# A change to a kernel

A Trainium2 kernel in Tile. Each change is traced through the code before it is run; then its result is given, and at the end why.

## The reference

~~~python
import math
import jax, jax.numpy as jnp
from jax import lax
import numpy as np
D_MODEL = 1024
BATCH = 1
SEQ = 512
DEPTH = 1
N_META = 16
BLOCK_Q = 128
RMS_EPS = 1e-6
MLA_HEADS = 16
MLA_Q_RANK = 256
MLA_KV_RANK = 128
MLA_NOPE_DIM = 64
MLA_ROPE_DIM = 32
MLA_V_DIM = 64
MLA_WIDTH = MLA_HEADS * MLA_V_DIM
MLA_SCALE = 1.0 / math.sqrt(MLA_NOPE_DIM + MLA_ROPE_DIM)
ROPE_THETA = 10000.0
FOX_HEADS = 16
FOX_HEAD_DIM = 64
FOX_WIDTH = FOX_HEADS * FOX_HEAD_DIM
FOX_SCALE = 1.0 / math.sqrt(FOX_HEAD_DIM)
IN_SPLITS = (MLA_Q_RANK, MLA_KV_RANK, MLA_ROPE_DIM, MLA_WIDTH,
             FOX_WIDTH, FOX_WIDTH, FOX_WIDTH, FOX_HEADS, FOX_WIDTH,
             D_MODEL, D_MODEL)
IN_WIDTH = sum(IN_SPLITS)
kernel_name = 'hybrid_mla_fox_gated_merge'
def rmsnorm(x, g):
    xf = x.astype(jnp.float32)
    y = xf * lax.rsqrt(jnp.mean(xf * xf, axis=-1, keepdims=True) + RMS_EPS)
    return (y * g.astype(jnp.float32)).astype(x.dtype)
def rope(x, pos):
    half = x.shape[-1] // 2
    inv_freq = ROPE_THETA ** (-jnp.arange(half, dtype=jnp.float32) / half)
    ang = pos.astype(jnp.float32)[:, None] * inv_freq[None, :]
    cos, sin = jnp.cos(ang), jnp.sin(ang)
    x1 = x[..., :half].astype(jnp.float32)
    x2 = x[..., half:].astype(jnp.float32)
    return jnp.concatenate([x1 * cos - x2 * sin, x1 * sin + x2 * cos], axis=-1).astype(x.dtype)
def causal_block_attention(q, k, v, scale, cum=None):
    B, H, L, _ = q.shape
    n_real = L - N_META
    nb = n_real // BLOCK_Q
    key_pos = jnp.arange(L)
    def attend(qb, qpos, cq=None):
        s = jnp.einsum('bhqd,bhkd->bhqk', qb, k, preferred_element_type=jnp.float32) * scale
        if cq is not None:
            s = s + (cq[..., :, None] - cum[:, :, None, :])
        s = jnp.where(key_pos[None, :] <= qpos[:, None], s, -jnp.inf)
        p = jax.nn.softmax(s, axis=-1)
        return jnp.einsum('bhqk,bhkd->bhqd', p.astype(v.dtype), v)
    out_meta = attend(q[:, :, :N_META], key_pos[:N_META],
                      None if cum is None else cum[:, :, :N_META])
    def to_blocks(a):
        a = a[:, :, N_META:]
        a = a.reshape((B, H, nb, BLOCK_Q) + a.shape[3:])
        return jnp.moveaxis(a, 2, 0)
    xs = (to_blocks(q), key_pos[N_META:].reshape(nb, BLOCK_Q))
    if cum is not None:
        xs = xs + (to_blocks(cum),)
    out_real = lax.map(lambda args: attend(*args), xs)
    out_real = jnp.moveaxis(out_real, 0, 2).reshape(B, H, n_real, v.shape[-1])
    return jnp.concatenate([out_meta, out_real], axis=2)
def setup_inputs(seed: int = 0) -> dict:
    key = jax.random.key(seed)
    ks = jax.random.split(key, 13)
    f32 = jnp.float32
    def gain(k, n):
        return 1.0 + 0.1 * jax.random.normal(k, (DEPTH, n), f32)
    def dense(k, fan_in, fan_out):
        return jax.random.normal(k, (DEPTH, fan_in, fan_out), f32) * fan_in ** -0.5
    return {
        'x': jax.random.normal(ks[0], (BATCH, SEQ, D_MODEL), f32),
        'meta_tokens': jax.random.normal(ks[1], (N_META, D_MODEL), f32),
        'pre_norm_g': gain(ks[2], D_MODEL),
        'w_in': dense(ks[3], D_MODEL, IN_WIDTH),
        'fox_forget_b': jax.random.uniform(ks[4], (DEPTH, FOX_HEADS), f32, 1.0, 4.0),
        'mla_q_norm_g': gain(ks[5], MLA_Q_RANK),
        'mla_kv_norm_g': gain(ks[6], MLA_KV_RANK),
        'w_uq': dense(ks[7], MLA_Q_RANK, MLA_HEADS * (MLA_NOPE_DIM + MLA_ROPE_DIM)),
        'w_ukv': dense(ks[8], MLA_KV_RANK, MLA_HEADS * (MLA_NOPE_DIM + MLA_V_DIM)),
        'w_br_mla': dense(ks[9], MLA_WIDTH, D_MODEL),
        'w_br_fox': dense(ks[10], FOX_WIDTH, D_MODEL),
        'w_out': dense(ks[11], D_MODEL, D_MODEL),
        'post_norm_g': gain(ks[12], D_MODEL),
    }
def reference(x, meta_tokens, pre_norm_g, w_in, fox_forget_b, mla_q_norm_g, mla_kv_norm_g,
              w_uq, w_ukv, w_br_mla, w_br_fox, w_out, post_norm_g):
    B, S, D = x.shape
    L = S + N_META
    pos = jnp.arange(L)
    h = jnp.concatenate([jnp.broadcast_to(meta_tokens[None].astype(x.dtype), (B, N_META, D)), x], axis=1)
    split_idx = np.cumsum(IN_SPLITS)[:-1].tolist()
    def fox_heads(t):
        return t.reshape(B, L, FOX_HEADS, FOX_HEAD_DIM).transpose(0, 2, 1, 3)
    for l in range(DEPTH):
        u = rmsnorm(h, pre_norm_g[l])
        proj = u @ w_in[l]
        (cq, ckv, k_pe_raw, z_mla, fq, fk, fv, f_logit, z_fox, gate_a, gate_b) = jnp.split(proj, split_idx, axis=-1)
        q = (rmsnorm(cq, mla_q_norm_g[l]) @ w_uq[l]).reshape(B, L, MLA_HEADS, MLA_NOPE_DIM + MLA_ROPE_DIM).transpose(0, 2, 1, 3)
        kv = (rmsnorm(ckv, mla_kv_norm_g[l]) @ w_ukv[l]).reshape(B, L, MLA_HEADS, MLA_NOPE_DIM + MLA_V_DIM).transpose(0, 2, 1, 3)
        q_nope, q_pe = q[..., :MLA_NOPE_DIM], q[..., MLA_NOPE_DIM:]
        k_nope, v_mla = kv[..., :MLA_NOPE_DIM], kv[..., MLA_NOPE_DIM:]
        k_pe = rope(k_pe_raw, pos)[:, None]
        q_m = jnp.concatenate([q_nope, rope(q_pe, pos)], axis=-1)
        k_m = jnp.concatenate([k_nope, jnp.broadcast_to(k_pe, (B, MLA_HEADS, L, MLA_ROPE_DIM))], axis=-1)
        o_mla = causal_block_attention(q_m, k_m, v_mla, MLA_SCALE)
        o_mla = o_mla.transpose(0, 2, 1, 3).reshape(B, L, MLA_WIDTH)
        y_mla = (o_mla * jax.nn.silu(z_mla)) @ w_br_mla[l]
        log_f = jax.nn.log_sigmoid((f_logit + fox_forget_b[l]).astype(jnp.float32)).transpose(0, 2, 1)
        cum = jnp.cumsum(log_f, axis=-1)
        o_fox = causal_block_attention(fox_heads(fq), fox_heads(fk), fox_heads(fv), FOX_SCALE, cum)
        o_fox = o_fox.transpose(0, 2, 1, 3).reshape(B, L, FOX_WIDTH)
        y_fox = (o_fox * jax.nn.silu(z_fox)) @ w_br_fox[l]
        mixed = (jax.nn.sigmoid(gate_a) * y_mla + jax.nn.sigmoid(gate_b) * y_fox) @ w_out[l]
        h = h + rmsnorm(mixed, post_norm_g[l])
    return h[:, N_META:]
_drawn_inputs = setup_inputs
def setup_inputs(seed=0):
    import zlib
    import numpy as np
    out = dict(_drawn_inputs(seed))
    spreads = {}
    factors = {}
    for name, (base, spread) in spreads.items():
        noise = np.random.default_rng([zlib.crc32(name.encode()), seed]).standard_normal(out[name].shape)
        drawn = base * np.exp(spread * noise) if base else spread * noise
        out[name] = __import__('jax').numpy.asarray(drawn.astype(out[name].dtype))
    for name, factor in factors.items():
        out[name] = (out[name] * factor).astype(out[name].dtype)
    return out
~~~

## The kernel

This version passes the check below. Parts that the changes do not touch are left out, as marked.

~~~python
import math
from contextlib import ExitStack, nullcontext
import numpy as np
import concourse.bass as bass
import concourse.tile as tile
from concourse import mybir
from concourse.masks import make_identity
from concourse._compat import with_exitstack
F32 = mybir.dt.float32
F32R = mybir.dt.float32r
F16 = mybir.dt.float16
BF16 = mybir.dt.bfloat16
I32 = mybir.dt.int32
AF = mybir.ActivationFunctionType
ALU = mybir.AluOpType
AX = mybir.AxisListType
PSUM = bass.MemoryType.PSUM
DRAM = bass.MemoryType.DRAM
D = 1024
S = 512
META = 16
L = S + META
NH = 16
KD = D // 128
EPS = 1e-6
R_Q = 256
R_KV = 128
NOPE = 64
ROPE = 32
HD = 64
THETA = 10000.0
# ... lines 32 to 38 stand in the diff
SF_STEP = 272
PN_STEP = 5
# ... lines 41 to 46 stand in the diff
def block_kernel(ctx: ExitStack, tc: tile.TileContext, x, meta_tokens, pre_norm_g, w_in, fox_forget_b,
                 mla_q_norm_g, mla_kv_norm_g, w_uq, w_ukv, w_br_mla, w_br_fox, w_out, post_norm_g,
                 rope_tok, rope_pe, out):
# ... lines 50 to 52 left out
    win = w_in[0].rearrange("(k p) f -> p k f", p=128)
# ... lines 54 to 57 left out
    const = ctx.enter_context(tc.tile_pool(name="const", bufs=1))
    dram = ctx.enter_context(tc.tile_pool(name="dram", bufs=1, space=DRAM))
    ident = const.tile([128, 128], F32, tag="ident", name="ident")
    make_identity(nc, ident)
# ... lines 62 to 69 stand in the diff
    qpe_dram = dram.tile([NH, 2, 2, 16, S], F32, tag="qpedram", name="qpe_dram")
    wp = ctx.enter_context(tc.tile_pool(name="wp", bufs=3))
    UP = 16
    uid = [0]
    written, sums_out = [False], []
    behind, lead, exps, held, first, halved, lowered = [], [], [], [], [], {}, {}
    def dma(out, src, start=None):
        with tc.issue_after(sums_out[0]) if written[0] and sums_out else nullcontext():
            ins = (start or nc.sync.dma_start)(out=out, in_=src)
        if written[0]:
            tc.keep_in_program_order(ins)
        return ins.ins
    def mm(*a, **k):
        nc.tensor.matmul(*a, **k)
    def tps(*a):
# ... lines 85 to 94 stand in the diff
            dims = src.shape[1:]
            w = int(np.prod(dims))
            names = "abcd"[: len(dims)]
            pat = f"p ({' '.join(names)}) -> p {' '.join(names)}"
            rv = raw[:, n : n + w].rearrange(pat, **{c: d for c, d in zip(names, dims)})
            dma(rv, src)
            parts.append((n, w))
            n += w
        return u, raw, parts, n
    low = [nc.gpsimd]
    def room_of(u, up=0):
        w = wp.tile([128, 2112], F32R, tag="w", name=f"w{u}")
        return [w[:, o + up : o + up + 1024] for o in (0, 1024)]
    def wsplit(ld, up=0):
        u, raw, parts, n = ld
        wh, wl = room_of(u, up)
        with tc.issue_after(behind[0]) if behind else nullcontext(), tc.high_priority(offset=first[0]) if first else nullcontext():
# ... lines 112 to 117 left out
    def weights(srcs, wrap, up=0):
        st = {}
        def load():
            if "l" not in st:
                st["l"] = wload(srcs())
        def get():
            load()
# ... lines 125 to 130 stand in the diff
    def passes(ps, wh, wl, ah, al, nk, sl):
        n = 0
        for k in range(nk):
            for w, a in ((wh, ah), (wh, al), (wl, ah)):
                mm(ps, w(k), a(k)[:, sl], start=(n == 0), stop=(n == 3 * nk - 1))
                n += 1
    thp = ctx.enter_context(tc.tile_pool(name="thp", bufs=5, side="right"))
    cctx = ExitStack()
    cqk = cctx.enter_context(tc.tile_pool(name="cqk", bufs=1))
    cTh, cTl = (cqk.tile([128, 3, ROW + L - META], F32R, tag=n, name=n)[:, :, ROW - META :] for n in ("cTh", "cTl"))
    accp = ctx.enter_context(tc.tile_pool(name="accp", bufs=3, space=PSUM))
    def acc(name):
        return accp.tile([128, 512], F32, tag="acc", name=name)
    ths = {}
# ... lines 145 to 150 stand in the diff
            return True
        for i, sl in enumerate(sls):
            n = sl.stop - sl.start
            for k in range(nk):
                def fn(i=i, sl=sl, k=k, n=n):
                    if "b" not in st:
# ... lines 157 to 162 stand in the diff
                    (wh, wl), (ah, al) = st["w"], act(k)
                    for q, (w, a) in enumerate(((wh, ah), (wh, al), (wl, ah))):
                        mm(ps, w(k), a[:, sl], start=(k == 0 and q == 0), stop=(k == nk - 1 and q == 2))
                    if k == nk - 1:
                        done(i, ps)
                out.append((3 * n / 2.4, fn))
# ... lines 169 to 186 stand in the diff
    fctx = ExitStack()
    hlp = fctx.enter_context(tc.tile_pool(name="hlp", bufs=2))
    fx = fctx.enter_context(tc.tile_pool(name="fx", bufs=1))
# ... lines 190 to 196 stand in the diff
            hl = hls[key]
# ... lines 198 to 211 stand in the diff
        pa1 = ph.enter_context(tc.tile_pool(name="pa1", bufs=1))
        pal = lctx.enter_context(tc.tile_pool(name="pal", bufs=1, side="right"))
        ppt = ph.enter_context(tc.tile_pool(name="ppt", bufs=2, space=PSUM))
        pps = ph.enter_context(tc.tile_pool(name="pps", bufs=2, space=PSUM, side="right"))
# ... lines 216 to 230 left out
        g8 = pa1.tile([KD, 128], F32, tag="g8", name="g8")
        nc.sync.dma_start(g8, pre_norm_g[0].rearrange("(k p) -> k p", p=128))
        gcol = pa1.tile([128, KD], F32, tag="gcol", name="gcol")
# ... lines 234 to 250 left out
        gq = pa1.tile([128, R_Q + R_KV], F32, tag="gq", name="gq")
        nc.sync.dma_start(gq[:, 0:R_Q], mla_q_norm_g[0:1].broadcast_to([128, R_Q]))
        nc.sync.dma_start(gq[:, R_Q:], mla_kv_norm_g[0:1].broadcast_to([128, R_KV]))
        rt = pa1.tile([128, 5, 4, 16], F32, tag="rt", name="rt")
        nc.sync.dma_start(rt, rope_tok)
        fb = pa1.tile([NH, 1], F32, tag="fb", name="fb")
# ... lines 257 to 266 stand in the diff
            ht = hts[t]
            hn = hns[t] = pa.tile([128, D], F32, tag="hn", name=f"hn{t}", bufs=3)
            st1 = sts[t] = pa.tile([128, 16], F32, tag="st1", name=f"st1_{t}")
            if t == 0:
                for i, sl in enumerate(halves):
# ... lines 272 to 284 left out
        def turn(t, which=range(2)):
            rows = 128 if t < 4 else META
            for half in which:
                pt = acc(f"pt{t}_{half}").rearrange("p (a b) -> p a b", a=4) if t in (1, 4) else \
                    ppt.tile([128, 4, 128], F32, tag="pt", name=f"pt{t}_{half}")
                pts0[t, half] = pt
                for kk in range(4):
                    k = 4 * half + kk
                    tps(pt[:, kk, :rows], hns[t][:rows, 128 * k : 128 * k + 128], ident[:rows, :rows])
        def turned(t, lo, ks, pin):
# ... lines 295 to 303 stand in the diff
        def turned_all(t):
            rows, d0 = (128, META + 128 * t) if t < 4 else (META, 0)
            for half in range(2):
                um = pa.tile([128, 4, 16], F32, tag="um", name=f"um{t}_{half}")
                ks, ts = slice(4 * half, 4 * half + 4), slice(d0, d0 + rows)
                nc.vector.tensor_tensor(out=um, in0=pts0[t, half][:, :, :rows], op=ALU.mult,
# ... lines 310 to 315 stand in the diff
            if t not in psms:
                psms[t] = acc("psm4") if t == 4 else pps.tile([128, 512], F32, tag="psm", name=f"psm{t}")
            rows = 128 if t < 4 else META
            ts = slice(d0, d0 + rows)
            for k in ks:
# ... lines 321 to 324 left out
        def back(t):
            rows, d0, q0 = (128, META + 128 * t, 0) if t < 4 else (META, 0, R_Q)
            psm = psms[t]
            sm = pa.tile([128, NSM], F32, tag="sm", name=f"sm{t}")
            st2 = pa.tile([128, 16], F32, tag="st2", name=f"st2_{t}")
# ... lines 330 to 336 stand in the diff
                for cs in range(2):
                    nc.vector.tensor_tensor(out=tm[i][:rows, cs], in0=psm[:rows, k0 + 16 * i : k0 + 16 * i + 16],
                                            in1=rt[:rows, t, 2 * i + cs], op=ALU.mult)
# ... lines 340 to 346 stand in the diff
            return sm
        def latent(t, sm):
            rows, d0, q0 = (128, META + 128 * t, 0) if t < 4 else (META, 0, R_Q)
            k0 = R_Q + R_KV
            pc = pps.tile([128, 4, 128], F32, tag="pc", name=f"pc{t}", bufs=1)
# ... lines 352 to 364 left out
        pin = tc.keep_in_program_order
        free = lambda ins: ins
        spun = acc("spun")
        for _ in range(10):
            mm(spun, KP[1][:, 0:128], KP[1][:, 0:512], start=True, stop=True)
        gps = ppt.tile([128, 4, 128], F32, tag="pt", name="gps")
# ... lines 371 to 377 stand in the diff
        squares(1, pin)
        scaled(1, pin)
        for c in range(3):
            pin(small_hi(c, nc.gpsimd.tensor_copy))
        turned(0, 0, range(KD), pin)
# ... lines 383 to 388 left out
        pin(small_hi(3, nc.scalar.copy))
        small(0, (1,), range(2))
        small(0, (0, 1), range(2, 6))
        small(1, (0, 1), range(6))
        small(0, (0, 1), range(6, KD))
# ... lines 394 to 399 stand in the diff
        scaled(4, pin)
        squares(3, pin)
        scaled(3, pin)
        small(0, (2,))
        sms = {0: back(0)}
        turn(2)
        turn(4)
# ... lines 407 to 435 stand in the diff
        nc.scalar.activation(fa[:, 0], fa[:, 0], AF.Exp, scale=-1.0)
        nc.scalar.activation(fa[:, 0], fa[:, 0], AF.Ln, bias=1.0)
        nc.gpsimd.tensor_scalar(out=fa[:, 1], in0=fT, scalar1=-1.0 / SC_FOX, scalar2=0.0, op0=ALU.mult, op1=ALU.max)
        nc.vector.scalar_tensor_tensor(out=fa[:, 1], in0=fa[:, 0], scalar=1.0 / SC_FOX, in1=fa[:, 1], op0=ALU.mult, op1=ALU.add)
        run(qk[7:])
        with tc.issue_after(lowered[("k", 1, 0), 1]):
            nc.vector.tensor_tensor_scan(out=fa[:, 0], data0=fa[:, 1], data1=fa[:, 2], initial=0.0, op0=ALU.add,
                                         op1=ALU.add)
# ... lines 444 to 466 stand in the diff
            return lambda name: stp.tile([128, 512], F32, tag=tag, name=name)
        def ov_bank(name):
            return ovp.tile([128, 512], F32, tag="ov", name=name)
        def two(tag):
            return lambda name: bank(tag + name[-1])(name)
        keybank[0] = lambda name: bank("b0")(name) if name[-1] == "0" else acc(name)
        cb = [[thp.tile([128, L], F32, tag="th", name=f"cb{n}{h}") for h in range(2)] for n in "pm"]
# ... lines 474 to 479 left out
        ptt = ac.tile([128, 18, 512], F16, tag="pt", name="pt")
# ... lines 481 to 486 left out
        gT = []
# ... lines 488 to 493 left out
            def load():
                if not ld:
                    ld.append(wload([wuq[:, :, 192 * pr : 192 * pr + 192], wukv[:, 256 * pr : 256 * pr + 256]]))
# ... lines 497 to 517 left out
            def room():
                if g == 0:
                    return [ptt[:, 8 * n : 8 * n + 8].rearrange("p a b -> p (a b)").bitcast(F32).rearrange("p (c s) -> p c s", c=4)
                            for n in range(2)]
                return gT[0][:, 4:8], gT[1][:, 4:8]
# ... lines 523 to 565 left out
        def k_mla(pr):
            return unit(f"mk{pr}", lambda: by_k(mw[pr][2], 1), ckv_act, 1, ALLT, hl_done(("k", 0, pr), L, HALF), two("b"))
        vsc = {}
        def v_unit(br, pr):
            st = {}
            if br == 0:
# ... lines 572 to 578 stand in the diff
                    st["ps"] = ps
                sc = st["sc"]
                nc.vector.tensor_reduce(out=sc[:, i : i + 1], in_=ps, op=ALU.max, axis=AX.X, apply_absolute_value=True)
                if i == 0:
                    return
                nc.vector.tensor_scalar(out=sc[:, 2:3], in0=sc[:, 0:1], scalar1=sc[:, 1:2], scalar2=None, op0=ALU.max)
                nc.vector.tensor_single_scalar(out=sc[:, 2:3].bitcast(I32), in_=sc[:, 2:3].bitcast(I32),
                                               scalar=0x7F800000, op=ALU.bitwise_and)
# ... lines 587 to 593 stand in the diff
                parts = [(vh[:, 0, 64 : 64 + META], lead, vh[:, 0, 0:META])]
                for q, p in enumerate((st["ps"][:, META:], ps)):
                    p = p.rearrange("p (j c) -> p j c", c=128)
                    hi, lo = (vh[:, 4 * q + 1 : 4 * q + 5].rearrange("p (j l) c -> p j l c", l=2)[:, :, l] for l in range(2))
                    nc.scalar.activation(hi, p, AF.Copy, scale=sc[:, 3:4])
# ... lines 599 to 620 stand in the diff
            nm_ = f"{br}{pr}"
            q, k = hls["q", br, pr], hls["k", br, pr]
            def sets(h, b, c0, w):
                hs = slice(64 * h, 64 * h + 64)
                qs, ks = slice(128 * b, 128 * b + 128), slice(c0, c0 + w)
# ... lines 626 to 734 left out
            def values():
                po = ov_bank(f"ov{nm_}")
                ph = [po[64 * h : 64 * h + 64] for h in range(2)]
                for h in range(2):
                    mm(ph[h], vps[br][0:80, 0, 64 * h : 64 * h + 64], pts[h][0:80, 0], start=True, stop=False)
                for j in range(4):
                    for i, (v, p) in enumerate(((0, 0), (0, 1), (1, 0))):
# ... lines 742 to 748 stand in the diff
            written[0] = True
            for x in range(2):
                store0(x, a, b)
# ... lines 752 to 768 left out
        def feed(br, pr):
            q = (q_mla, q_fox)[br](pr)
            k = (k_mla, k_fox)[br](pr)
            v, vts[br, pr] = v_unit(br, pr)
# ... lines 773 to 780 stand in the diff
        g = gate_unit()
        opening = pe0 + v + [(0, in_order)] + g[:4]
        begun = g[4:]
        fills = []
        for si, (br, pr) in enumerate(stages):
# ... lines 786 to 791 left out
            elif not last:
                fill = vts[br, pr] + q + k[:KD] + v + k[KD:]
            else:
                g = gate_unit()
                fill = vts[br, pr] + g + gate_unit() + gate_unit()
            if si == 5:
                pe, rest1, _ = pe_unit(1)
# ... lines 799 to 805 stand in the diff
        for r in (64, 32, 96):
            nc.sync.dma_start(f32(KP[0][r : r + ROPE]), f32(KP[0][0:ROPE]))
# ... lines 808 to 815 stand in the diff
        behind.clear()
        late = []
        for si, (br, pr) in enumerate(stages):
            last = si + 1 == len(stages)
            sc, n0, n1, va = attention(br, pr)
            fill = fills[si]
# ... lines 822 to 838 left out
            else:
# ... lines 840 to 844 left out
                run(fill[3:5])
                if si == 1:
                    behind[:] = exps[:1]
                if si == 2:
                    behind.clear()
# ... lines 850 to 860 stand in the diff
                        fill[17][1].prep()
                if br:
                    behind[:] = [halved[("k", 1, pr), 1]]
                run(fill[11:12])
# ... lines 865 to 873 left out
                run(fill[12:])
            written[0] = False
            if si == 1:
                behind[:] = [halved[("k", 1, 1), 0]]
            late = [va]
# ... lines 879 to 884 stand in the diff
    with ExitStack() as mg:
        mg.enter_context(tc.manual_schedule(engines={mybir.EngineType.PE}))
        m1 = mg.enter_context(tc.tile_pool(name="m1", bufs=1, side="right"))
        mgg = ExitStack()
        m2 = mgg.enter_context(tc.tile_pool(name="m2", bufs=1))
        HK = KD // 2
        gh, gl = (m2.tile([128, KD, S], F32R, tag=n, name=n) for n in ("gh", "gl"))
        thx[0] = mgg.enter_context(tc.tile_pool(name="thx", bufs=2))
        sp = mgg.enter_context(tc.tile_pool(name="sp", bufs=5, space=PSUM))
        tb = [m1.tile([128, HK, 512], F32, tag=f"tb{n}", name=f"tb{n}") for n in range(4)]
# ... lines 895 to 902 stand in the diff
                split_lo(nc.vector, gl[:, k], gT[br][:, k], gh[:, k])
        def py(i, br):
            def get():
                return by_k(wunit([wbr[br][:, :, 128 * i : 128 * i + 128]])[0], KD)
            def done(_, ps):
# ... lines 908 to 929 left out
        lo_, up = slice(0, 256), slice(256, 512)
# ... lines 931 to 939 left out
        def pair_py(i, br):
# ... lines 941 to 944 left out
            X, Y, Z = (sp.tile([128, 512], F32, tag="s", name=f"{n}{i}{br}")[:, 0:256] for n in "xyz")
# ... lines 946 to 973 left out
            t2 = take(b11)
            prod(X, A11, w11, True, False)
            nc.scalar.copy(c11, X)
# ... lines 977 to 982 stand in the diff
            nc.scalar.copy(c12, X)
            w22 = take(b22)
# ... lines 985 to 994 left out
            closed[i] = gated(c21, th1, up, X, False).ins
        closed = {}
        pairs = [pair_py(i, 1) for i in range(HK)]
        with tc.issue_after(normed[0]):
            split_to(A11, g11)
# ... lines 1000 to 1023 stand in the diff
                    for half in range(2):
                        k0 = HK * q + 2 * half
                        nc.sync.dma_start(tb[n][:, 2 * half : 2 * half + 2], wout[:, k0 : k0 + 2, 512 * c : 512 * c + 512])
            with tc.issue_after(closed[i]):
                for n in ((), (0,), (1,), (2, 3))[i]:
                    for half in range(2):
# ... lines 1030 to 1038 stand in the diff
                    ssum(slice({4: 0, 5: 2, 7: 3}[n], {4: 2, 5: 3, 7: 4}[n]))
        nc.scalar.activation(eps_t[0:1, 0:1], ths[PAIRED[-1], 0][0:1, 0:1], AF.Square)
        nc.scalar.activation(eps_t[0:1, 0:1], eps_t[0:1, 0:1], AF.Sqrt)
# ... lines 1042 to 1047 left out
        jk = op5.tile([128, 512], F32, tag="po", name="jk")
# ... lines 1049 to 1065 left out
        pin = tc.keep_in_program_order
        def block(ps, a, t0, w, c, r, first, last, cs=slice(0, 512)):
# ... lines 1068 to 1080 left out
        def squares_of(src, t, n, w=512):
# ... lines 1082 to 1085 left out
        def scaled_g(t, sl, src=None):
# ... lines 1087 to 1094 left out
        X, Z = ([op5.tile([128, 512], F32, tag="po", name=f"{n}{r}") for r in range(2)] for n in "xz")
        Y = [acc(f"y{r}") for r in range(2)]
# ... lines 1097 to 1143 left out
    half = ROPE // 2
    inv = np.float32(THETA) ** (-np.arange(half, dtype=np.float32) / np.float32(half))
# ... lines 1146 to 1173 left out
~~~

## The check

Each version is built for the chip and then run in the instruction-level simulator with its race detector on. The run must end, and the outputs must be finite and agree with the reference within bounds. A version can fail by a data race, a semaphore race, a deadlock, NaN or inf, wrong values, a read of memory that it has not written, or a refusal by the build. The simulator fills memory that was never written with NaN and refuses most reads of bytes that still belong to an earlier tile. Tile gives a tile its slot at its first write; tiles of one tag take their slots in the order in which the code first writes them, while other ready work may be reordered; a deadlock over slots is found when the kernel is built.

## Change 1, to the kernel above

~~~diff
--- before.py
+++ after.py
@@ -32,7 +32,7 @@
 O_CQ, O_ZM, O_FQ, O_FK, O_FV, O_F, O_ZF, O_GA, O_GB = 0, 416, 1440, 2464, 3488, 4512, 4528, 5552, 6576
 NSM = R_Q + R_KV + ROPE + NH
 SC_MLA = 1.0 / math.sqrt(NOPE + ROPE)
-SC_FOX = 1.0 / math.sqrt(HD)
+SC_FOX = 4.0 / math.sqrt(HD)
 NEG = -1.0e30
 PSCALE = 512.0
 GRP = ((0, 1, 2), (3,))
@@ -41,6 +41,7 @@
 HALF = 272
 CUT = 240
 ROW = 64
+ROW16 = 32
 def f32(ap):
     return ap.bitcast(F32)
 @with_exitstack
@@ -62,8 +63,12 @@
     eps_t = const.tile([128, 32], F32, tag="eps", name="eps_t")
     nc.gpsimd.memset(eps_t[:, 0:1], EPS)
     nc.gpsimd.memset(eps_t[:, 1:2], 4.0 * EPS)
-    uT0 = [const.tile([128, KD, ROW + L - META], F32R, tag=n, name=n) for n in ("uTh", "uTl")]
-    uTh, uTl = (t[:, :, ROW - META :] for t in uT0)
+    uTh, uTl = [const.tile([128, KD, L], F32R, tag=f"token{n}", name=n) for n in ("uTh", "uTl")]
+    hTh, hTl = (const.tile([128, KD, ROW16 + L - META], F16, tag=f"token{n}", name=n)[:, :, ROW16 - META :] for n in ("hTh", "hTl"))
+    spread = const.tile([128, 128], BF16, tag="spread", name="spread")
+    nc.gpsimd.memset(spread, 2.0 ** -14)
+    su = const.tile([128, 16], F32, tag="su", name="su")
+    junk = const.tile([128, 512], BF16, tag="junk", name="junk")
     padp = ctx.enter_context(tc.tile_pool(name="padp", bufs=1, side="right"))
     pad = padp.tile([128, 40], F32, tag="pad", name="pad")
     c_dram = dram.tile([NH, L], F32, tag="cdram", name="c_dram")
@@ -85,10 +90,17 @@
         nc.tensor.transpose(*a)
     def split_lo(eng, lo, src, hi):
         return eng.tensor_tensor(out=lo, in0=src, in1=f32(hi), op=ALU.subtract)
-    def wload(srcs):
+    loads, more = [0], [None]
+    def wload(srcs, room=None):
         uid[0] += 1
         u = uid[0]
-        raw = wp.tile([128, 1024], F32, tag="wraw", name=f"wraw{u}")
+        loads[0] += 1
+        if room is not None:
+            raw = room()
+        elif more[0] is not None and loads[0] % 5 > 2:
+            raw = more[0].tile([128, 1024], F32, tag="wraw2", name=f"wraw{u}")
+        else:
+            raw = wp.tile([128, 1024], F32, tag="wraw", name=f"wraw{u}")
         n = 0
         parts = []
         for src in srcs:
@@ -125,6 +137,63 @@
             return wrap(wsplit(st["l"], up))
         get.load = load
         return get
+    scp = ctx.enter_context(tc.tile_pool(name="scp", bufs=6))
+    scale_bank = [None]
+    def scales(ws):
+        st = {}
+        def peak(j):
+            raw = ws[j].load()[1]
+            if "sc" not in st:
+                st["sc"] = scp.tile([128, 16], F32, tag="sc", name=f"sc{ws[0].src and uid[0]}")
+            mp = st["sc"][:, 0:1].bitcast(BF16)[:, j : j + 1]
+            nc.vector.scalar_tensor_tensor(out=junk, in0=raw[:, 0:512], scalar=2.0 ** -100, in1=raw[:, 512:1024],
+                                           op0=ALU.mult, op1=ALU.mult, accum_out=mp)
+        def run_():
+            if "done" in st:
+                return
+            st["done"] = True
+            for w in ws:
+                w.peak()
+            sc, n = st["sc"], len(ws)
+            ps = scale_bank[0](f"scale{uid[0]}")[:, 0:n]
+            mm(ps, spread, sc[:, 0:1].bitcast(BF16)[:, 0:n], start=True, stop=True)
+            t, inv, r = (sc[:, o : o + n] for o in (2, 4, 6))
+            nc.vector.tensor_single_scalar(out=t.bitcast(I32), in_=ps.bitcast(I32), scalar=0x7F800000, op=ALU.bitwise_and)
+            nc.vector.reciprocal(inv, t)
+            nc.gpsimd.tensor_scalar(out=r, in0=t, scalar1=su[:, 5:6], scalar2=1.0, op0=ALU.mult, op1=ALU.mult)
+            for j, w in enumerate(ws):
+                w.s, w.r = inv[:, j : j + 1], r[:, j : j + 1]
+        for j, w in enumerate(ws):
+            w.scale, w.at = run_, j
+            w.lift = lambda j=j: peak(j)
+    class Halved:
+        def __init__(self, src, room=None):
+            self.src, self.room, self.ld, self.seen, self.scale = src, room, None, False, None
+        def load(self):
+            if self.ld is None:
+                self.ld = wload([self.src()], self.room)
+            return self.ld
+        def peak(self):
+            if not self.seen:
+                self.seen = True
+                self.lift()
+        def __call__(self):
+            if self.scale is None:
+                scales([self])
+            self.scale()
+            u, raw, parts, n = self.ld
+            room = wp.tile([128, 2112], F32R, tag="w", name=f"w{u}")
+            hi, lo = (room.bitcast(F16)[:, o : o + 1024] for o in (0, 1024))
+            with tc.issue_after(behind[0]) if behind else nullcontext(), tc.high_priority(offset=first[0]) if first else nullcontext():
+                nc.scalar.activation(hi, raw, AF.Copy, scale=self.s)
+            with tc.issue_after(held[0]) if held else nullcontext():
+                if low[0] is nc.vector:
+                    nc.vector.scalar_tensor_tensor(out=lo, in0=raw, scalar=self.s, in1=hi, op0=ALU.mult, op1=ALU.subtract)
+                else:
+                    whole_ = f32(room[:, 1024:2048])
+                    nc.gpsimd.tensor_scalar(out=whole_, in0=raw, scalar1=self.s, scalar2=1.0, op0=ALU.mult, op1=ALU.mult)
+                    nc.gpsimd.tensor_tensor(out=lo, in0=whole_, in1=hi, op=ALU.subtract)
+            return by_k((hi, lo), KD)
     def by_k(part, nk):
         h, l = (t.rearrange("p (k f) -> p k f", k=nk) for t in part)
         return (lambda k: h[:, k, :]), (lambda k: l[:, k, :])
@@ -145,6 +214,7 @@
     def unit(name, getw, act, nk, sls, done, banks=None):
         st = {}
         out = []
+        middle = min(4, nk - 1)
         def prep():
             if "w" not in st:
                 st["w"] = getw()
@@ -157,6 +227,9 @@
                         st["b"] = prep()
                         for load in getattr(out[0][1], "nxt", ()):
                             load()
+                    if k == middle and not i:
+                        for job in getattr(out[0][1], "jobs", ()):
+                            job()
                     if k == 0:
                         st["ps"] = (banks or acc)(f"{name}{i}")
                     ps = st["ps"][:, :n]
@@ -169,18 +242,20 @@
         out[0][1].prep = prep
         if hasattr(getw, "load"):
             out[0][1].load = getw.load
+        if isinstance(getw, Halved):
+            out[0][1].halved = getw
         return out
     keybank = [None]
     REAL = [slice(META, L)]
     ALLT = [slice(0, HALF), slice(HALF, L)]
     def u_act(k):
-        return uTh[:, k, :], uTl[:, k, :]
+        return hTh[:, k, :], hTl[:, k, :]
     def cq_act(k):
         return cTh[:, k, :], cTl[:, k, :]
     def ckv_act(k):
         return cTh[:, 2, :], cTl[:, 2, :]
-    def win_w(off, i, up=0):
-        return weights(lambda: [win[:, :, off + 128 * i : off + 128 * i + 128]], lambda w: by_k(w[0], KD), up)
+    def win_w(off, i, room=None):
+        return Halved(lambda: win[:, :, off + 128 * i : off + 128 * i + 128], room)
     def run(steps):
         for _, fn in steps:
             fn()
@@ -190,7 +265,7 @@
     KP = [fx.tile([128, L], F32R, tag=n, name=n) for n in ("KPH", "KPL")]
     nc.vector.memset(f32(KP[1]), 0.0)
     hls = {}
-    def hl_done(key, n, w):
+    def hl_done(key, n, w, getw=None):
         def done(i, ps):
             if i == 0:
                 hls[key] = hlp.tile([128, 2, n], F32R, tag=f"hl{key[0]}", name="hl" + "".join(map(str, key)))
@@ -198,14 +273,18 @@
             o = w * i
             w_ = min(w, n - o)
             with tc.high_priority(offset=30), tc.issue_after(normed[0]) if key == ("q", 0, 0) else nullcontext():
-                halved[key, i] = nc.scalar.copy(hl[:, 0, o : o + w_], ps).ins
+                hi, lo = hl[:, 0, o : o + w_], hl[:, 1, o : o + w_]
+                halved[key, i] = (nc.scalar.activation(hi, ps, AF.Copy, scale=getw.r) if getw else nc.scalar.copy(hi, ps)).ins
             with tc.high_priority(offset=30):
-                lowered[key, i] = split_lo(nc.vector, hl[:, 1, o : o + w_], ps, hl[:, 0, o : o + w_]).ins
+                lowered[key, i] = (nc.vector.scalar_tensor_tensor(out=lo, in0=ps, scalar=getw.r, in1=f32(hi), op0=ALU.mult,
+                                                                  op1=ALU.subtract) if getw else split_lo(nc.vector, lo, ps, hi)).ins
         return done
     def q_fox(pr):
-        return unit(f"fq{pr}", win_w(O_FQ, pr), u_act, KD, REAL, hl_done(("q", 1, pr), S, S))
+        w = win_w(O_FQ, pr)
+        return unit(f"fq{pr}", w, u_act, KD, REAL, hl_done(("q", 1, pr), S, S, w))
     def k_fox(pr):
-        return unit(f"fk{pr}", win_w(O_FK, pr, UP), u_act, KD, ALLT, hl_done(("k", 1, pr), L, HALF), keybank[0])
+        w = win_w(O_FK, pr)
+        return unit(f"fk{pr}", w, u_act, KD, ALLT, hl_done(("k", 1, pr), L, HALF, w), keybank[0])
     lctx = ExitStack()
     with ExitStack() as ph:
         pa = ph.enter_context(tc.tile_pool(name="pa", bufs=2))
@@ -257,10 +336,11 @@
         nc.sync.dma_start(fb, fox_forget_b.rearrange("a h -> h a"))
         fa = pal.tile([NH, 3, L], F32, tag="fa", name="fa")
         nc.gpsimd.memset(fa[:, 2], 0.0)
-        fT = pal.tile([NH, L], F32, tag="fT", name="fT")
+        fT = thp.tile([128, L], F32, tag="th", name="fT")[0:NH]
         def rstd(dst, ss, n, epsc, rows, pin=lambda ins: ins):
             pin(nc.scalar.activation(dst, ss, AF.Sqrt, bias=eps_t[:rows, epsc : epsc + 1], scale=1.0 / n))
             pin(nc.vector.reciprocal(dst, dst))
+        nc.vector.tensor_reduce(out=su[0:KD, 8:9].bitcast(BF16)[:, 0:1], in_=g8, op=ALU.max, axis=AX.X, apply_absolute_value=True)
         hns, sts, pts0, squared = {}, {}, {}, {}
         def squares(t, pin):
             rows = 128 if t < 4 else META
@@ -295,9 +375,9 @@
             rows, d0 = (128, META + 128 * t) if t < 4 else (META, 0)
             for k in ks:
                 src = pts0[t, k // 4][:, k % 4, :rows]
-                hi, gk = uTh[:, k, d0 : d0 + rows], gcol[:, k : k + 1]
+                hi, gk = (uTh if t < 2 else hTh)[:, k, d0 : d0 + rows], gcol[:, k : k + 1]
                 if lo:
-                    pin(nc.vector.scalar_tensor_tensor(out=uTl[:, k, d0 : d0 + rows], in0=src, scalar=gk, in1=f32(hi),
+                    pin(nc.vector.scalar_tensor_tensor(out=uTl[:, k, d0 : d0 + rows], in0=src, scalar=gk, in1=f32(hi) if t < 2 else hi,
                                                        op0=ALU.mult, op1=ALU.subtract))
                 else:
                     pin(nc.scalar.activation(hi, src, AF.Copy, scale=gk))
@@ -310,6 +390,20 @@
                                         in1=gcol[:, ks].unsqueeze(2).broadcast_to([128, 4, rows]))
                 nc.scalar.copy(uTh[:, ks, ts], um)
                 split_lo(nc.vector, uTl[:, ks, ts], um, uTh[:, ks, ts])
+                nc.gpsimd.tensor_copy(hTh[:, ks, ts], um)
+                nc.gpsimd.tensor_tensor(out=hTl[:, ks, ts], in0=um, in1=hTh[:, ks, ts], op=ALU.subtract)
+        def widened(t, half, lo):
+            ks, ts = slice(4 * half, 4 * half + 4), slice(META + 128 * t, META + 128 * t + 128)
+            if lo:
+                nc.gpsimd.tensor_copy(hTl[:, ks, ts], f32(uTl[:, ks, ts]))
+            else:
+                nc.gpsimd.tensor_copy(uTh[:, ks, ts], hTh[:, ks, ts])
+        def narrowed(t):
+            ts = slice(META + 128 * t, META + 128 * t + 128)
+            rest = pa.tile([128, D], F32, tag="hn", name=f"rest{t}", bufs=3).rearrange("p (k s) -> p k s", k=KD)
+            nc.gpsimd.tensor_copy(hTh[:, :, ts], f32(uTh[:, :, ts]))
+            nc.gpsimd.tensor_tensor(out=rest, in0=f32(uTh[:, :, ts]), in1=hTh[:, :, ts], op=ALU.subtract)
+            nc.gpsimd.tensor_tensor(out=hTl[:, :, ts], in0=rest, in1=f32(uTl[:, :, ts]), op=ALU.add)
         psms = {}
         def small(t, which, ks=range(KD)):
             d0, q0 = (META + 128 * t, 0) if t < 4 else (0, R_Q)
@@ -330,7 +424,7 @@
             k0 = R_Q + R_KV
             both = [(a, b, i) for a, b, i in ((0, R_Q, 0), (R_Q, k0, 1)) if a >= q0]
             for a, b, i in both:
-                squared[t] = nc.scalar.activation(sm[:rows, a:b], psm[:rows, a:b], AF.Square, scale=(b - a) ** -0.5,
+                squared[t] = nc.scalar.activation(sm[:rows, a:b], psm[:rows, a:b], AF.Square, scale=su[:rows, 3 + i : 4 + i],
                                                   accum_out=st2[:rows, i : i + 1]).ins
             tm = [pa.tile([128, 2, 16], F32, tag="tm", name=f"tm{t}"), psm[:, NSM : NSM + 32].rearrange("p (c f) -> p c f", c=2)]
             for i in range(2):
@@ -340,7 +434,7 @@
             nc.vector.tensor_tensor(out=sm[:rows, k0 : k0 + 32].rearrange("p (a b) -> p a b", a=2), in0=tm[0][:rows],
                                     in1=tm[1][:rows], op=ALU.add)
             rstd(st2[:rows, 2 + both[0][2] : 4], st2[:rows, both[0][2] : 2], 1, 0, rows)
-            nc.scalar.copy(sm[:rows, k0 + 32 :], psm[:rows, k0 + 32 : NSM])
+            nc.scalar.activation(sm[:rows, k0 + 32 :], psm[:rows, k0 + 32 : NSM], AF.Copy, scale=su[:rows, 1:2])
             for a, b, i in both:
                 nc.vector.scalar_tensor_tensor(out=sm[:rows, a:b], in0=psm[:rows, a:b], scalar=st2[:rows, 2 + i : 3 + i],
                                                in1=gq[:rows, a:b], op0=ALU.mult, op1=ALU.mult)
@@ -371,7 +465,14 @@
         tps(gps[:, 0, 0:KD], g8, ident[0:KD, 0:KD])
         squares(0, pin)
         scaled(0, pin)
-        pin(nc.vector.tensor_copy(gcol, gps[:, 0, 0:KD]))
+        mm(gps[:, 1, 0:1], spread[0:KD], su[0:KD, 8:9].bitcast(BF16)[:, 0:1], start=True, stop=True)
+        pin(nc.vector.tensor_single_scalar(out=su[:, 0:1].bitcast(I32), in_=gps[:, 1, 0:1].bitcast(I32), scalar=0x7F800000,
+                                           op=ALU.bitwise_and))
+        pin(nc.vector.tensor_scalar(out=su[:, 1:2], in0=su[:, 0:1], scalar1=2.0 ** -100, scalar2=32.0, op0=ALU.max, op1=ALU.mult))
+        pin(nc.vector.reciprocal(su[:, 2:3], su[:, 1:2]))
+        pin(nc.vector.tensor_scalar(out=gcol, in0=gps[:, 0, 0:KD], scalar1=su[:, 2:3], scalar2=None, op0=ALU.mult))
+        for c, f in ((3, R_Q ** -0.5), (4, R_KV ** -0.5), (5, 0.5)):
+            nc.gpsimd.tensor_scalar(out=su[:, c : c + 1], in0=su[:, 1:2], scalar1=f, scalar2=None, op0=ALU.mult)
         turn(0)
         for _ in range(4):
             mm(spun, KP[1][:, 0:128], KP[1][:, 0:512], start=True, stop=True)
@@ -394,6 +495,8 @@
         small(1, (0, 1), range(6, KD))
         for c in (1, 2, 3):
             pin(small_lo(c, nc.vector))
+        nc.gpsimd.tensor_scalar(out=rt, in0=rt, scalar1=su[:, 1:2], scalar2=1.0, op0=ALU.mult, op1=ALU.mult)
+        nc.gpsimd.tensor_scalar(out=gq, in0=gq, scalar1=su[:, 1:2], scalar2=1.0, op0=ALU.mult, op1=ALU.mult)
         squares(2, pin)
         scaled(2, pin)
         squares(4, pin)
@@ -407,29 +510,44 @@
         small(1, (2,))
         turned_all(4)
         turned(2, 0, range(KD), free)
+        for half in range(2):
+            widened(2, half, 0)
         turned(2, 1, range(KD), free)
         sms[1] = back(1)
+        narrowed(0)
+        narrowed(1)
         three, first_half, second_half = (0, 1, 2), range(KD // 2), range(KD // 2, KD)
         small(4, three)
         sms[4] = back(4)
         latent(0, sms[0])
         turn(3, (0,))
         turned(3, 0, first_half, free)
+        widened(3, 0, 0)
         turned(3, 1, first_half, free)
         small(2, three, first_half)
         turn(3, (1,))
         turned(3, 0, second_half, free)
+        widened(3, 1, 0)
         turned(3, 1, second_half, free)
+        qk = q_fox(0) + k_fox(0)
+        fq_, fk_ = (fn.halved for _, fn in qk if hasattr(fn, "halved"))
+        scales([fq_, fk_])
         latent(1, sms[1])
         small(2, three, second_half)
+        scale_bank[0] = lambda name: ppt.tile([128, 4, 128], F32, tag="pt", name=name)[:, 0]
+        fq_.scale()
+        for t in (2, 3):
+            for half in range(2):
+                widened(t, half, 1)
+        behind[:] = [squared[1]]
+        qk[0][1].prep()
         sms[2] = back(2)
         small(3, three, first_half)
         latent(4, sms[4])
         small(3, three, second_half)
         sms[3] = back(3)
         latent(2, sms[2])
-        qk = q_fox(0) + k_fox(0)
-        behind[:] = [squared[1]]
+        qk[8][1].prep()
         run(qk[:7])
         latent(3, sms[3])
         nc.scalar.activation(fa[:, 0], fT, AF.Abs)
@@ -444,23 +562,25 @@
         with tc.issue_after(halved[("k", 1, 0), 1]):
             nc.scalar.activation(pad[0:1, 0:1], eps_t[0:1, 0:1], AF.Exp)
         nc.sync.dma_start(c_dram, fa[:, 0])
-    gctx = ctx.enter_context(ExitStack())
+    scale_bank[0] = acc
     PAIRED = [i + 4 * j for i in range(4) for j in range(2)]
     gates = [(i, br) for br in (1, 0) for i in PAIRED]
     thx = [None]
-    def gate_unit():
+    def gate_unit(room=None):
         i, br = gates.pop(0)
+        w = win_w((O_GA, O_GB)[br], i, room)
         def done(_, ps):
             if len(ths) % 7 > 4:
                 ths[i, br] = thx[0].tile([128, S], F32, tag="thx", name=f"th{i}{br}")
             else:
                 ths[i, br] = thp.tile([128, L], F32, tag="th", name=f"th{i}{br}")[:, 0:S]
-            nc.scalar.activation(ths[i, br], ps, AF.Tanh, scale=0.5)
-        return unit(f"pg{i}{br}", win_w((O_GA, O_GB)[br], i), u_act, KD, REAL, done)
+            nc.scalar.activation(ths[i, br], ps, AF.Tanh, scale=w.r)
+        return unit(f"pg{i}{br}", w, u_act, KD, REAL, done)
     with ExitStack() as att:
         att.enter_context(tc.manual_schedule(engines={mybir.EngineType.PE}))
         ac = att.enter_context(tc.tile_pool(name="ac", bufs=1))
         aw = att.enter_context(tc.tile_pool(name="aw", bufs=2))
+        more[0] = att.enter_context(tc.tile_pool(name="wx", bufs=2))
         stp = att.enter_context(tc.tile_pool(name="stp", bufs=1, space=PSUM))
         ovp = att.enter_context(tc.tile_pool(name="ovp", bufs=1, space=PSUM))
         def bank(tag):
@@ -572,7 +692,7 @@
                 get = lambda: by_k(mw[pr][3], 1)
                 nk, act = 1, ckv_act
             else:
-                get, nk, act = win_w(O_FV, pr, UP), KD, u_act
+                get, nk, act = win_w(O_FV, pr), KD, u_act
             def done(i, ps):
                 if i == 0:
                     st["sc"] = aw.tile([128, 16], F32, tag="vsc", name=f"vsc{br}{pr}", bufs=4)
@@ -587,7 +707,11 @@
                 nc.vector.tensor_scalar(out=sc[:, 2:3], in0=sc[:, 2:3], scalar1=2.0 ** -100, scalar2=2.0 ** -14,
                                         op0=ALU.max, op1=ALU.mult)
                 nc.vector.reciprocal(sc[:, 3:4], sc[:, 2:3])
-                nc.gpsimd.tensor_scalar(out=sc[:, 4:5], in0=sc[:, 2:3], scalar1=0.5 / PSCALE, scalar2=None, op0=ALU.mult)
+                if br:
+                    nc.gpsimd.tensor_scalar(out=sc[:, 4:5], in0=sc[:, 2:3], scalar1=get.r, scalar2=2.0 / PSCALE, op0=ALU.mult,
+                                            op1=ALU.mult)
+                else:
+                    nc.gpsimd.tensor_scalar(out=sc[:, 4:5], in0=sc[:, 2:3], scalar1=1.0 / PSCALE, scalar2=None, op0=ALU.mult)
                 lead = st["ps"][:, 0:META]
                 nc.scalar.activation(vh[:, 0, 0:64].rearrange("p (r c) -> p r c", c=32)[:, :, 0:META],
                                      lead.unsqueeze(1).broadcast_to([128, 2, META]), AF.Copy, scale=sc[:, 3:4])
@@ -599,22 +723,25 @@
                     parts.append((lo, p, hi))
                 for lo, p, hi in parts:
                     nc.vector.scalar_tensor_tensor(out=lo, in0=p, scalar=sc[:, 3:4], in1=hi, op0=ALU.mult, op1=ALU.subtract)
-                vsc[br, pr] = sc[:, 4:5]
+                vsc[br, pr] = sc
             def tr():
                 dma(vps[br], vh.rearrange("p t c -> p (t c)"), nc.sync.dma_start_transpose)
             return unit(f"v{br}{pr}", get, act, nk, ALLT, done, two("c")), [(0, tr)]
         sils = {}
         def z_unit(br, pr):
+            w = win_w((O_ZM, O_ZF)[br], pr)
             def done(i, pz):
                 sil = aw.tile([128, S], F32, tag="sil", name=f"sil{br}{pr}")
                 with tc.high_priority(offset=60), nullcontext() if pr or not br else tc.issue_after(normed[0]):
-                    ins = nc.scalar.activation(sil, pz, AF.Tanh, scale=0.5)
+                    ins = nc.scalar.activation(sil, pz, AF.Tanh, scale=w.r)
                     nc.vector.scalar_tensor_tensor(out=sil, in0=sil, scalar=1.0, in1=pz, op0=ALU.add, op1=ALU.mult)
                 if written[0] and not br:
                     behind.append(ins.ins)
                 sils[br, pr] = sil
+                sc = vsc[br, pr]
+                nc.gpsimd.tensor_scalar(out=sc[:, 5:6], in0=w.r, scalar1=sc[:, 4:5], scalar2=1.0, op0=ALU.mult, op1=ALU.mult)
             room = ov_bank if br and not pr else None
-            return unit(f"z{br}{pr}", win_w((O_ZM, O_ZF)[br], pr), u_act, KD, REAL, done, room)
+            return unit(f"z{br}{pr}", w, u_act, KD, REAL, done, room)
         def attention(br, pr):
             scale = (SC_MLA, SC_FOX)[br]
             three_first = (br, pr) == stages[0]
@@ -742,7 +869,7 @@
                         for h in range(2):
                             mm(ph[h][:, 128 * j :], vps[br][:, 1 + 2 * j + v, 64 * h : 64 * h + 64], pts[h][:, 1 + 2 * j + p, 128 * j :], start=False,
                                stop=(j == 3 and i == 2))
-                nc.vector.scalar_tensor_tensor(out=gT[br][:, pr, :], in0=po, scalar=vsc[br, pr], in1=sils[br, pr],
+                nc.vector.scalar_tensor_tensor(out=gT[br][:, pr, :], in0=po, scalar=vsc[br, pr][:, 5:6], in1=sils[br, pr],
                                                op0=ALU.mult, op1=ALU.mult)
             return scores, norm(0), norm(1), values
         def stores(a, b):
@@ -773,8 +900,12 @@
             return q, k, v
         def ahead(steps):
             fns = [fn for _, fn in steps if hasattr(fn, "load")]
+            ws = [fn.halved for fn in fns if hasattr(fn, "halved")]
+            for n in range(0, len(ws), 2):
+                scales(ws[n : n + 2])
             for n, fn in enumerate(fns):
-                fn.nxt = [f.load for f in fns[n + 1 : n + 4]]
+                fn.nxt = [f.halved.peak if hasattr(f, "halved") else f.load for f in fns[n + 1 : n + 5]]
+                fn.jobs = [f.halved.scale for f in fns[n + 1 : n + 3] if hasattr(f, "halved")] + [f.prep for f in fns[n + 1 : n + 3]]
         v, vts[1, 0] = v_unit(1, 0)
         pe0, rest0, store0 = pe_unit(0)
         pe_rest = [(0, lambda x=x: rest0(x)) for x in range(2)]
@@ -799,7 +930,8 @@
                 fill[17:17] = pe
             fills.append(fill)
         tail = gate_unit()
-        ahead(opening + sum(fills, []) + tail)
+        after = [gate_unit() for _ in range(2)]
+        ahead(opening + sum(fills, []) + tail + sum(after, []))
         run(pe0)
         sums_out[:] = bias(0)
         behind.clear()
@@ -808,8 +940,7 @@
         nc.sync.dma_start(f32(KP[1][64 : 64 + ROPE]), f32(KP[1][0:ROPE]))
         masked_bias()
         lctx.close()
-        gpool = gctx.enter_context(tc.tile_pool(name="gpool", bufs=1, side="right"))
-        gT += [gpool.tile([128, KD, S], F32, tag=n, name=n) for n in ("gT0", "gT1")]
+        gT += [const.tile([128, KD, S], F32, tag=f"tokenuT{n}", name=f"gT{i}") for i, n in enumerate("hl")]
         run(opening[len(pe0) : -4])
         behind[:] = [halved[("k", 1, 0), 1]]
         run(opening[-4:])
@@ -850,11 +981,11 @@
                 n0()
                 if pr and not (br or last):
                     bias(pr + 1)
-                run(fill[5:9])
                 if si == 1:
                     low[0] = nc.vector
                     fill[9][1].prep()
                     low[0] = nc.gpsimd
+                run(fill[5:9])
                 run(fill[9:11])
                 if si == 1:
                     with tc.high_priority(offset=60):
@@ -879,6 +1010,7 @@
         run(tail[:4])
         va()
         run(tail[4:])
+    more[0] = None
     fctx.close()
     cctx.close()
     low[0] = nc.vector
@@ -895,8 +1027,14 @@
         a1 = [m1.tile([128, HK, 256], F32R, tag=n, name=n) for n in ("a1h", "a1l")]
         a2 = [m1.tile([128, HK, S], F32R, tag=n, name=n) for n in ("a2h", "a2l")]
         mx = gT[0]
-        sh, sl = ([t.rearrange("p k s -> p (k s)")[:, 1024 * j : 1024 * j + 1024].rearrange("p (k s) -> p k s", k=HK)
-                   for j in range(4)] for t in uT0)
+        sh, sl = [], []
+        def spare_room(n, dt):
+            return m1.tile([128, 1024], dt, tag=f"room{n}", name=f"room{n}_{uid[0]}")
+        def sum_rooms():
+            for n in "hl":
+                t = const.tile([128, 2, 1024], F32R, tag=f"tokenhT{n}", name=f"sums{n}")
+                sh.extend(t[:, j].rearrange("p (k s) -> p k s", k=HK) for j in range(2))
+            sl.extend(spare_room(n, F32R).rearrange("p (k s) -> p k s", k=HK) for n in range(4))
         def halved_g(br):
             for k in range(KD):
                 nc.scalar.copy(gh[:, k], gT[br][:, k])
@@ -977,6 +1115,7 @@
             w21 = take(b21)
             prod(Z, S1, t1, True, False)
             nc.scalar.copy(c22, Z)
+            yield "half"
             t3 = take(b12)
             comb(b21, b21, b11)
             prod(X, S2, t2, False, False)
@@ -1000,24 +1139,34 @@
             split_to(A22, g22)
             comb(g22, g21, g22, ALU.add)
             split_to(S1, g22)
-        run(gate_unit())
+        run(after[0])
         next(pairs[0])
         with tc.issue_after(normed[0]):
             comb(g21, g11, g21)
             comb(g11, g22, g11)
             split_to(S2, g11)
         next(pairs[0])
-        run(gate_unit())
+        run(after[1])
         with tc.issue_after(normed[0]):
             split_to(A12, g12)
             comb(g12, g12, g11)
             split_to(S3, g21)
             split_to(S4, g12)
+        def bank_s(name):
+            return sp.tile([128, 512], F32, tag="s", name=name)
+        scale_bank[0] = bank_s
+        later = [gate_unit(lambda n=n: spare_room(n % 4, F32)) for n in range(len(gates))]
+        lws = [u[0][1].halved for u in later]
+        for n in range(0, len(lws), 2):
+            scales(lws[n : n + 2])
         for i in range(HK):
-            for _ in pairs[i]:
-                pass
+            for w in lws[2 * i : 2 * i + 2]:
+                w.peak()
+            for at in pairs[i]:
+                if at:
+                    lws[2 * i].scale()
             for half in range(2):
-                run(gate_unit())
+                run(later[2 * i + half])
                 held.clear()
             if i == 0:
                 for n, (q, c) in enumerate(((0, 0), (0, 1), (1, 1), (1, 0))):
@@ -1030,9 +1179,12 @@
                         tsum(n, half)
         halved_g(0)
         for n, i in enumerate(PAIRED):
+            if not n:
+                lws[-1].scale()
             py(i, 0)
-            if gates:
-                run(gate_unit())
+            if not n:
+                run(later[-1])
+                sum_rooms()
             elif n >= 4:
                 done = n // 2 if n < 7 else HK
                 if n in (4, 5, 7):
~~~

### Trace

1. Hunks in diff order.
 - Constants: `SC_FOX` becomes 4/8 and `ROW16 = 32` is new.
 - `uTh, uTl` lose their row pad. New `const` tiles: `hTh, hTl` (F16), `spread` (BF16), `su`, `junk`.
 - `wload` gains `room` and a second pool `more[0]`, tag `wraw2`.
 - New `scales` and `Halved`: pool `scp`, six `sc` slots, PSUM through `scale_bank[0]`, halves in tag `w`.
 - `unit` gains `jobs` and `halved`; `u_act` reads `hTh, hTl`; `win_w` returns `Halved`.
 - `hl_done` scales by `getw.r`; `fT` moves to tag `th`.
 - `turned`, `widened` and `narrowed` move tokens between uT and hT. `back`, `gcol`, `rt` and `gq` take `su`.
 - `gate_unit`, `z_unit` and `v_unit` take `w.r`; `vsc` becomes the whole scale tile.
 - `gT` reuses the uT tags; sums reuse the hT tags; the merge preloads its gates.

2. Token scale. `spread` is 2^-14 everywhere. `su[0:KD, 8:9]` receives in BF16 the max of |g8| per row, about 1.3. The matmul over 8 partitions gives about 10.4 * 2^-14, and the mask 0x7F800000 leaves 2^-11. Then `su[:, 1]` = 2^-11 * 32 = 2^-6 and `su[:, 2]` = 64, so `gcol` is 64 g. A normalized element is at most sqrt(1024) = 32, so |u| is at most about 32 * 1.3 * 64 = 2700, inside F16's 65504. The power of two is bounded by a sum of peaks, so no row can overflow. This closes.

3. Scale algebra. `r` is t * `su[:, 5]`, and `su[:, 5]` = su1 * 0.5. PSUM holds the true value / (t * su1), so q and k come out halved, a product of 1/4, and `SC_FOX = 4.0 / math.sqrt(HD)` restores it. The forget sums divide by the same `SC_FOX`. For z, `scale=w.r` gives tanh(z/2), and `sc[:, 5:6]` carries `w.r` once, giving z/2 * (1 + tanh). For v, fox uses `get.r` * 2 / PSCALE, which is the true v, and MLA uses 1 / PSCALE. The algebra closes, provided that `t` is a sensible power of two.

4. Is `t` sensible for a weight? The producer is `scalar_tensor_tensor(out=junk, in0=raw[:, 0:512], scalar=2.0 ** -100, in1=raw[:, 512:1024], op0=ALU.mult, op1=ALU.mult, accum_out=mp)`. Each element is raw0 * 2^-100 * raw1. `w_in` is drawn with deviation 1024^-0.5 = 2^-5, so one product is about 2^-10 * 2^-100 = 2^-110, of either sign. This is not a magnitude of the weight; it holds the floor constant as a factor.

5. Follow it for `fq_`, the first weight. If the accumulator adds, 512 signed terms give about 22.6 * 2^-110, near 2^-105.5. BF16 has the exponent range to hold that. `mm(ps, spread, ...)` sums 128 such values, about 11 times larger, times 2^-14: near 2^-116. The mask drops sign and mantissa, so `t` is about 2^-116, a normal fp32. `nc.vector.reciprocal(inv, t)` gives about 2^116. Even with no cancellation, 512 * 128 aligned products of 2^-110 times 2^-14 reach only about 2^-108, so `inv` is at least around 2^108. If the accumulator multiplies instead, the result underflows to 0 and `inv` is inf. Neither reading gives a usable scale.

6. Consumer: `nc.scalar.activation(hi, raw, AF.Copy, scale=self.s)`, with `hi` an F16 view. A weight of 2^-5 becomes about 2^111, while F16 ends below 2^16. Nearly every element of `hi` is out of range and becomes inf. Then `whole_` is finite in fp32 at about 2^111, and `tensor_tensor(out=lo, in0=whole_, in1=hi, op=ALU.subtract)` is finite minus inf, so -inf of the other sign. The matmuls add `wh*ah`, `wh*al` and `wl*ah` into one bank: inf of mixed sign, which is NaN. The first write of such halves comes in `qk[0][1].prep()`, while `latent` is still running. Does anything downstream clamp it? `hl_done` only multiplies by `getw.r`, and inf or NaN survives that. This follows to a failure.

7. Would the build refuse first? `mp` is BF16 and is an accumulator output, with a two-byte start at column j of a 4-byte word in SBUF. Element alignment is met. The Trainium skill, on the VectorE operands page, says accumulator reads reject int32; it does not name BF16. Whether a builder check objects to a BF16 accumulator cannot be read from the printed lines, so it remains a possibility only. `junk` is a BF16 SBUF output, `spread` and the `sc` view are both BF16 for the matmul, and the PSUM bank is read through a 4-byte bitcast by VectorE only. GpSimd touches `t`, `su`, `rt` and `gq`, all SBUF. These close.

8. F16 room. `room` has 2112 F32R columns; its F16 view holds `hi` at 0..1023 and `lo` at 1024..2047, which are fp32 columns 0..1023. `whole_` is fp32 columns 1024..2047. They do not overlap.

9. hT writers. Token tiles 0 and 1 come from `narrowed`, 2 and 3 from `turned` (high half) and `widened(t, half, 1)` (low half), and the meta rows from `turned_all(4)`. `hTh[:, :, ROW16 - META :]` leaves 528 columns, all covered. `uTh` for tiles 2 and 3 is written by `widened(.., 0)` before `small` reads it in code order. This closes.

10. Reused tags. `gT` needs 8 * 512 * 4 = 16384 bytes in a slot of 8 * 528 * 4 = 16896. The sums tile needs 2 * 1024 * 4 = 8192 in 8 * 544 * 2 = 8704. `sum_rooms()` comes after `run(later[-1])`, the last reader of hT. Gates: 16 in all, with 1 in the opening, 3 in the last fill, 1 tail and 2 `after`, leaving 9; pairs use 8 and `later[-1]` is the ninth. This closes.

11. `fT` in tag `th`: one slot, and `cb` takes four of five, so no slot is exceeded before `fT` is released. The space sum cannot be formed, but `gpool`'s 32 KiB is gone against 17 KiB of hT and 8 KiB of `wx`.

12. Weighing. The layout and the algebra hold. The weight scale of steps 4 to 6 is certain on every schedule: the two multiplications yield about 2^-116, the reciprocal about 2^116, and the F16 halves overflow to inf, then NaN in PSUM. A builder objection to the BF16 accumulator is the only earlier rival and is merely possible. The forecast is inf or NaN on the way, first met at the halving of the first fox query weight.

Verdict before the run: it produces NaN or inf (chance of passing: 4 in 100).

### Result

The version produced NaN or inf.

~~~text
NonfiniteError: the PE array's copy of I-633's weights has 16384 nonfinite elements, 100%
~~~

## Trying a fix

Steps 4 to 6 found it. The 16384 nonfinite elements are one 128 by 128 slice of `hi`, 100% overflowed; I-633 is likely the first `fq0` matmul. `peak` must supply a true absolute maximum, and `t` its own 2^-100 floor, for every `Halved` weight.

~~~diff
--- before.py
+++ after.py
@@ -69,5 +69,4 @@
     nc.gpsimd.memset(spread, 2.0 ** -14)
     su = const.tile([128, 16], F32, tag="su", name="su")
-    junk = const.tile([128, 512], BF16, tag="junk", name="junk")
     padp = ctx.enter_context(tc.tile_pool(name="padp", bufs=1, side="right"))
     pad = padp.tile([128, 40], F32, tag="pad", name="pad")
@@ -147,6 +146,5 @@
                 st["sc"] = scp.tile([128, 16], F32, tag="sc", name=f"sc{ws[0].src and uid[0]}")
             mp = st["sc"][:, 0:1].bitcast(BF16)[:, j : j + 1]
-            nc.vector.scalar_tensor_tensor(out=junk, in0=raw[:, 0:512], scalar=2.0 ** -100, in1=raw[:, 512:1024],
-                                           op0=ALU.mult, op1=ALU.mult, accum_out=mp)
+            nc.vector.tensor_reduce(out=mp, in_=raw, op=ALU.max, axis=AX.X, apply_absolute_value=True)
         def run_():
             if "done" in st:
@@ -160,4 +158,5 @@
             t, inv, r = (sc[:, o : o + n] for o in (2, 4, 6))
             nc.vector.tensor_single_scalar(out=t.bitcast(I32), in_=ps.bitcast(I32), scalar=0x7F800000, op=ALU.bitwise_and)
+            nc.vector.tensor_scalar(out=t, in0=t, scalar1=2.0 ** -100, scalar2=1.0, op0=ALU.max, op1=ALU.mult)
             nc.vector.reciprocal(inv, t)
             nc.gpsimd.tensor_scalar(out=r, in0=t, scalar1=su[:, 5:6], scalar2=1.0, op0=ALU.mult, op1=ALU.mult)
~~~

Row peaks near 0.1 sum to about 13, so `t` is near 2^-11 and `inv` near 2^11. A weight is at most the sum of peaks, so its scaled value stays near or below 2^15, inside F16. The reduction has the form already used for `g8`, BF16 output included. Dropping `junk` only frees space. The remaining risk is a fault hidden so far: a race among the reused tags, or values out of bounds. Chance of passing: 83 in 100.

The patched version passed the check.

The run confirms that finite, usable weight scales let the check pass; it does not name I-633's source, and the patched version was not run on a chip. The patch cures the fault and keeps the F16 halves and their scaling. It gives up only `junk` and its fused product, and adds one VectorE instruction for the floor in each call of `run_` that computes scales. The floor was not tested alone; it could equally sit on the peak in `peak`.

## Why change 1 failed

The rule is range arithmetic from the code: any scale applied before data is narrowed to F16 must leave the data inside F16's range. Here the scale is a power of two that should come from the weight's magnitude, and the signed product with its factor of 2^-100 is not that magnitude. Before the change `win_w` went through `weights` into F32R halves, with no measured scale and a wide exponent range. A chip would be harmed (not run): no F16 value can hold 2^111, whether it overflows or saturates.

The trace in hindsight. The forecast was right, and steps 4 to 6 decided it; recounted, they hold, as does the bound of 2^-108 for aligned products (2^16 terms of 2^-110, times 2^-14). The result settles the doubt of step 7: the build accepted the BF16 accumulator output. The run stopped at the weights, so the NaN in PSUM was not reached. The gate count of step 10 assumes no further `gate_unit()` call in the left-out lines, though the patched version, with the same layout but for `junk`, passed.

To carry over. When a change scales data by the reciprocal of a measured peak before narrowing to F16, compute the statistic with the real input size and check that it is a magnitude, with any floor joined by max and not by multiplication.
